# A change to a kernel

A Trainium2 kernel in raw Bass. Each change is traced through the code before it is run; then its result is given, and at the end why.

## The inputs

From the reference program:

~~~python
D_MODEL = 1024
BATCH = 1
SEQ = 1024
DEPTH = 1
N_META = 16
CHUNK = 64
GDN_HEADS = 8
GDN_DK = 128
GDN_DV = 128
GDN_CONV = 4
RET_HEADS = 4
RET_DK = 256
RET_DV = 256
D_FF = 2816
FFN_CONV = 3
ROPE_BASE = 10000.0
EPS = 1e-6
GDN_QK = GDN_HEADS * GDN_DK
GDN_V = GDN_HEADS * GDN_DV
RET_QK = RET_HEADS * RET_DK
RET_V = RET_HEADS * RET_DV
IN_WIDTHS = (GDN_QK, GDN_QK, GDN_V, GDN_V, GDN_HEADS, GDN_HEADS,
             RET_QK, RET_QK, RET_V, RET_V, D_MODEL, D_MODEL)
D_IN = sum(IN_WIDTHS)
SPLIT_IDX = tuple(int(i) for i in np.cumsum(IN_WIDTHS)[:-1])
kernel_name = 'hybrid_gdn_retention_convffn_meta'
_drawn_inputs = setup_inputs
def setup_inputs(seed: int = 0) -> dict:
    key = jax.random.key(seed)
    ks = jax.random.split(key, 16)
    f32 = jnp.float32
    nrm = lambda k, shape, s: jax.random.normal(k, shape, f32) * s
    dt = jnp.exp(jax.random.uniform(ks[6], (DEPTH, GDN_HEADS), f32, math.log(1e-3), math.log(1e-1)))
    return {
        'x': nrm(ks[0], (BATCH, SEQ, D_MODEL), 1.0),
        'meta': nrm(ks[1], (N_META, D_MODEL), 1.0),
        'norm1': 1.0 + nrm(ks[2], (DEPTH, D_MODEL), 0.02),
        'w_in': nrm(ks[3], (DEPTH, D_MODEL, D_IN), D_MODEL ** -0.5),
        'gdn_conv_w': nrm(ks[4], (DEPTH, GDN_CONV, 2 * GDN_QK + GDN_V), GDN_CONV ** -0.5),
        'gdn_a_log': jnp.log(jax.random.uniform(ks[5], (DEPTH, GDN_HEADS), f32, 1.0, 16.0)),
        'gdn_dt_bias': dt + jnp.log(-jnp.expm1(-dt)),
        'gdn_norm': 1.0 + nrm(ks[7], (DEPTH, GDN_DV), 0.02),
        'w_out': nrm(ks[8], (DEPTH, D_MODEL, D_MODEL), D_MODEL ** -0.5),
        'norm2': 1.0 + nrm(ks[9], (DEPTH, D_MODEL), 0.02),
        'w_ffn_up': nrm(ks[10], (DEPTH, D_MODEL, 2 * D_FF), D_MODEL ** -0.5),
        'ffn_conv_w': nrm(ks[11], (DEPTH, FFN_CONV, 2 * D_FF), FFN_CONV ** -0.5),
        'ffn_conv_b': nrm(ks[12], (DEPTH, 2 * D_FF), 0.02),
        'w_ffn_down': nrm(ks[13], (DEPTH, D_FF, D_MODEL), D_FF ** -0.5),
        'norm_f': 1.0 + nrm(ks[14], (D_MODEL,), 0.02),
    }
def setup_inputs(seed=0):
    import zlib
    import numpy as np
    out = dict(_drawn_inputs(seed))
    spreads = {}
    factors = {'norm1': 3.116, 'gdn_norm': 8.0, 'norm2': 10.973, 'ffn_conv_b': 22.117, 'norm_f': 23.601}
    for name, (base, spread) in spreads.items():
        noise = np.random.default_rng([zlib.crc32(name.encode()), seed]).standard_normal(out[name].shape)
        drawn = base * np.exp(spread * noise) if base else spread * noise
        out[name] = __import__('jax').numpy.asarray(drawn.astype(out[name].dtype))
    for name, factor in factors.items():
        out[name] = (out[name] * factor).astype(out[name].dtype)
    return out
~~~

## The kernel

This version passes the check below. Parts that the changes do not touch are left out, as marked.

~~~python
import math
from contextlib import ExitStack
import numpy as np
import concourse.bass as bass
from concourse import mybir
F32 = mybir.dt.float32
F32R = mybir.dt.float32r
ACT = mybir.ActivationFunctionType
ALU = mybir.AluOpType
AX = mybir.AxisListType
SB_BASE, SB_BYTES = 16512, 212832
P = 128
D = 1024
KC = D // P
# ... lines 15 to 19 left out
T = FRONT + META + SEQ
# ... lines 21 to 23 left out
N3 = T // 3
GH = 8
RH = 4
# ... lines 27 to 29 left out
GCONV = 4
FCONV = 3
EPS = 1e-6
SLOTS = 2
# ... lines 34 to 47 left out
PAR_GCONV = 0
PAR_N1 = PAR_GCONV + GCONV * 24
# ... lines 50 to 55 left out
PAR_A = PAR_FCONV
# ... lines 57 to 63 left out
C_BELOW = C_UPTO + P
C_L5 = C_BELOW + P
C_RDEC = C_L5 + 64
C_RROW = C_RDEC + RH * CH
C_RCOL = C_RROW + RH * CH
C_BLK = C_RCOL + RH
# ... lines 70 to 72 left out
BATCH = 4
NBATCH = 3
B32 = 32
INV_STEPS = 2 + 2 * (B32 - 1)
Q_EPS = EPS * P * P
def shape_constants():
    c = np.zeros((P, C_W_ALL), np.float64)
    i = np.arange(P)
    c[:, C_ID:C_ID + P] = np.eye(P)
# ... lines 82 to 84 left out
    c[:, C_BLK:C_BLK + 4] = i[:, None] // B32 == np.arange(4)[None, :]
    upto = i[:, None] <= i[None, :]
# ... lines 87 to 94 stand in the diff
        dec = np.where(upto, np.exp(np.minimum(i[None, :] - i[:, None], CH) * lg[h]), 0) * scale
        c[:, C_RDEC + CH * h:C_RDEC + CH * h + CH] = dec
        c[:, C_RROW + CH * h:C_RROW + CH * h + CH] = np.exp((i[None, :] + 1) * lg[h])
        c[:, C_RCOL + h] = np.exp((CH - 1 - i) * lg[h]) * scale
    half = HALF
    inv = (1.0 / (np.float32(10000.0) ** (np.arange(half, dtype=np.float32) / np.float32(half)))).astype(np.float32)
    pos = np.arange(META + SEQ, dtype=np.float32)
    ang = (pos[None, :] * inv[:, None]).astype(np.float32).astype(np.float64)
    rope = np.zeros((P, 2, T))
    rope[:, :, FRONT:] = np.stack([np.cos(ang), np.sin(ang)], 1)
    return c.astype(np.float32), rope.astype(np.float32)
def project_block(pe, psum, bank, wh, wl, xh, xl, k, col, n):
    for part, (w, x) in enumerate(((wh, xh), (wh, xl), (wl, xh))):
        for j in range(3):
            mm = pe.matmul(psum[:, bank + j, 0:n], w[:, k, :], x[:, k, col + n * j:col + n * j + n],
                           start=(k == 0 and part == 0), stop=(k == KC - 1 and part == 2))
    return mm
def project(pe, psum, bank, wh, wl, xh, xl, col, n, block_ready=None):
# ... lines 113 to 115 left out
        mm = project_block(pe, psum, bank, wh, wl, xh, xl, k, col, n)
    return mm
def project_two(pe, psum, wh, wl, xh, xl, col, n, block_ready, done, bank=0, by=1):
    for k in range(KC):
        pe.wait_ge(block_ready, k + 1)
        for s in range(SLOTS):
            mm = project_block(pe, psum, bank + 3 * s, wh[s], wl[s], xh, xl, k, col, n)
            if k == KC - 1:
                mm.then_inc(done, by)
def front_plan():
    plan = []
    add = plan.append
# ... lines 128 to 285 left out
def program(nc, io, sc, out):
    with ExitStack() as ctx:
# ... lines 288 to 294 left out
        def sem(name):
            return ctx.enter_context(nc.semaphore("f1_" + name))
        psum = ctx.enter_context(nc.psum_tensor("a_psum", [P, 8, 512], F32))
        arena = ctx.enter_context(nc.sbuf_tensor("arena", [P, SB_BYTES // 4], F32))
        xh = sb("xh", [P, KC, T], F32R)
        xl = sb("xl", [P, KC, T], F32R)
        w_raw = sb("w_raw", [P, KC, P])
        wh = [sb(f"w_hi{s}", [P, KC, P], F32R) for s in range(SLOTS)]
        wl = [sb(f"w_lo{s}", [P, KC, P], F32R) for s in range(SLOTS)]
        post = [sb(f"post{s}", [P, T]) for s in range(5)]
        par = sb("a_par", [P, PAR_A])
# ... lines 306 to 309 left out
        ones_r = sb("ones_r", [P, P], F32R)
# ... lines 311 to 314 left out
        ext = sb("ext", [P, 10 * 1024 + 512])
        post += [sb(f"post{s}", [P, T]) for s in (5, 6)]
        o_hi, o_lo = sb("o_hi", [P, GH, P], F32R), sb("o_lo", [P, GH, P], F32R)
# ... lines 318 to 327 left out
        raw, acc, st = post[0:2], post[2], post[3:5]
# ... lines 329 to 334 left out
        def erow(at, n=1024):
            return tile8(ext[:, at:at + n])
# ... lines 337 to 342 left out
        zero, rms = ext[:, 0:1024], ext[:, 6144:6144 + T]
        grows = ext[0:NCH * GH, 3200:3328]
        rope = ext[:, 1024:1024 + 2 * T].rearrange("p (a t) -> p a t", a=2)
        abT = y[0:2 * GH, 0:2, :].rearrange("p k t -> p (k t)")[:, 0:TW]
        rkd, rv, rqd, r_osq, r_ro, r_ost = (yrow(n) for n in range(6))
        xtmp, diag = y[:, 6, 0:256], yrow(7)
        r_in = erow(0, 3072)
        rS = ext[:, 3072:5120].rearrange("p (h a e) -> p h a e", h=RH, a=2)
        rsc = erow(5120, 512)
        mg, mk, md = (erow(0), erow(1024)), (erow(2048), erow(3072)), (brow(5), brow(6))
        comp, mb, xb, xc, xt = (ext[:, 5632 + 1024 * n:6656 + 1024 * n] for n in range(5))
# ... lines 354 to 370 stand in the diff
        stored = [sem(f"stored{s}") for s in range(2)]
        d_rope, d_conv, a_silu = (sem(n) for n in ("d_rope", "d_conv", "a_silu"))
        pe_ab, ab_step, rows_out, grow_stored = (sem(n) for n in (
            "pe_ab", "ab_step", "rows_out", "grow_stored"))
# ... lines 375 to 382 stand in the diff
            "mk_ld", "mg_ld", "m_st", "xc_ld", "q_ld", "k_ld"))
        v_ld, g_ld, m_ld, p_exp, p_q2, d_z = (sem(n) for n in ("v_ld", "g_ld", "m_ld", "p_exp", "p_q2", "d_z"))
        d_dec, a_dec, a_eg, p_qd, pe_qk, d_attn, pe_q5, d_q5, pe_r5, d_x5, pe_t6, a_x6, pe_q6, a_q6, pe_r6, d_x6 = (
            sem(n) for n in ("d_dec", "a_dec", "a_eg", "p_qd", "pe_qk", "d_attn", "pe_q5", "d_q5", "pe_r5", "d_x5",
                             "pe_t6", "a_x6", "pe_q6", "a_q6", "pe_r6", "d_x6"))
        pe_tv, d_vb, pe_tk, d_kd, pe_kS, d_R, pe_T, a_v, pe_o, a_osq, a_osh, d_osl, pe_su, d_S, pe_oss, a_oln = (
            sem(n) for n in ("pe_tv", "d_vb", "pe_tk", "d_kd", "pe_kS", "d_R", "pe_T", "a_v", "pe_o", "a_osq", "a_osh",
                             "d_osl", "pe_su", "d_S", "pe_oss", "a_oln"))
        a_oro, d_on, oa_st = (sem(n) for n in ("a_oro", "d_on", "oa_st"))
        a_sig, d_gate, o_ld, yb_ld, yb_st = (sem(n) for n in ("a_sig", "d_gate", "o_ld", "yb_ld", "yb_st"))
        h_in, y_high, y_split, h_added, squared, summed, ss_ready, rms2, x2_hi, x2_split = (sem(n) for n in (
            "h_in", "y_high", "y_split", "h_added", "squared", "summed", "ss_ready", "rms2", "x2_hi", "x2_split"))
        f_evac, conv, silu, prod, act_hi, act_lo, d_in, d_hi, d_lo, down, added = (sem(n) for n in (
            "f_evac", "conv", "silu", "prod", "act_hi", "act_lo", "d_in", "d_hi", "d_lo", "down", "added"))
        o_sqd, o_sum, o_ss, o_rms, out_d, out_st = (sem(n) for n in (
# ... lines 398 to 400 left out
        def const(at, n):
            return cst[:, at:at + n]
        ident, ones = const(C_ID, P), const(C_ONES, P)
        eps, epsq = const(C_EPS, 1), const(C_EPSQ, 1)
        def third(buf, j):
            return buf[:, N3 * j:N3 * j + N3]
        def heads(g):
            return slice(4 * g, 4 * g + 4)
        def four(bank):
            return psum[:, bank, :].rearrange("p (h c) -> p h c", c=P)
# ... lines 411 to 418 stand in the diff
            return tab.rearrange("p (o c) -> p o c", o=1)
        def col(tab):
# ... lines 421 to 423 left out
        sq, ssq, rbc = (post[0][:, 0:C_W], post[1][:, 0:C_W]), post[3][:, 0:C_W], post[4][:, 0:C_W]
        f_raw, f_acc = [x[:, 0:C_W] for x in post[0:2]], [x[:, 0:SEQ] for x in post[2:4]]
        o_sqb, o_sum2, o_sq7 = ([x[:, 512 * n:512 * n + 512] for n in range(2)] for x in post[0:3])
# ... lines 427 to 441 left out
        def _(sp):
# ... lines 443 to 450 left out
            for step in plan:
# ... lines 452 to 523 left out
                elif kind == "dl_g":
# ... lines 525 to 529 left out
                    sp.dma_start(dg.rearrange("p h c -> p (h c)"), sc["grow"][c * GH:c * GH + GH, :].rearrange(
                        "(o h) c -> o (h c)", o=1).broadcast_to((P, 1024))).then_inc(g_ld, 16)
                elif kind == "dl_a":
# ... lines 533 to 535 left out
                    elif c == 1:
                        sp.wait_ge(d_rosl, NCH)
# ... lines 538 to 542 left out
                elif kind == "dl_x":
                    c = a[0]
                    if c == 0:
# ... lines 546 to 554 stand in the diff
                        sp.wait_ge(pe_q6, c - 1)
# ... lines 556 to 562 stand in the diff
                        sp.wait_ge(pe_tv, c)
                    else:
                        stored_up_to(T_ZB - 1)
                        sp.wait_ge(d_ron, NCH)
# ... lines 567 to 616 left out
        def _(pe):
# ... lines 618 to 621 left out
            for step in plan:
                kind, a = step[0], step[1:]
                if kind == "proj":
# ... lines 625 to 630 left out
                    else:
                        pe.wait_ge(evac, 3 * T_AB - 3 if t == T_K and j < 2 else u - 1)
# ... lines 633 to 637 left out
                    mm.then_inc(units_done, 1)
                elif kind == "proj3":
                    t = a[0]
                    pe.wait_ge(w_lo, t + 1)
                    for k in range(KC):
                        if t == T_AB:
                            pe.wait_ge(x_split, KC + k + 1)
                        mm = project_block(pe, psum, 2 + 3 * (t - T_AB + 1), wh[t % 2], wl[t % 2], xh, xl, k, 0, N3)
                        if t < T_AB and k < KC - 1:
# ... lines 647 to 659 stand in the diff
                        for c in range(NCH):
                            mm = pe.transpose(psum[:, 7, c * 2 * GH:(c + 1) * 2 * GH],
                                              abT[:, c * CH:c * CH + CH], ident[0:2 * GH, 0:2 * GH])
                        mm.then_inc(pe_ab, 1)
                    elif a[0] == 1:
                        pe.wait_ge(ab_step, 12)
                        pe.matmul(psum[:, 7, 144:216], const(C_TRIU, P), gates[:, :, LOG_G], start=True, stop=True)
# ... lines 667 to 695 left out
                elif kind == "r_out":
# ... lines 697 to 699 left out
                    pe.wait_ge(d_ron, c)
                    if c:
                        pe.wait_ge(p_rqd, c + 1)
                        pe.wait_ge(d_rS, 4 * c)
# ... lines 704 to 712 left out
                    mm.then_inc(pe_ro, 1)
                elif kind == "r_ss":
# ... lines 715 to 723 stand in the diff
                    pe.wait_ge(d_rkd, c + 1)
                    if half:
                        pe.wait_ge(d_rS, 4 * c + 2)
                    for h in range(2 * half, 2 * half + 2):
# ... lines 728 to 730 left out
                        mm.then_inc(pe_rst, 1)
# ... lines 732 to 741 left out
                elif kind == "qk":
# ... lines 743 to 748 left out
                    elif c == 1:
                        pe.wait_ge(d_attn, 2)
                    else:
                        pe.wait_ge(d_ron, NCH)
                    for g in range(2):
                        for h in range(4 * g, 4 * g + 4):
                            mm = pe.matmul(four(4 + g)[:, h % 4, seen(c)], dk[c % 2][:, h, :], dq[c % 2][:, h, seen(c)],
                                           start=True, stop=True)
# ... lines 757 to 780 stand in the diff
                    for h in range(GH):
                        mm = pe.transpose(psum[0:64, 4, h * 64:h * 64 + 64], dxt[c % 2][0:64, h, 0:64],
                                          ident[0:64, 0:64])
                    mm.then_inc(pe_t6, 1)
                elif kind == "l6q":
# ... lines 786 to 792 stand in the diff
                    c = a[0]
# ... lines 794 to 801 stand in the diff
                    pe.wait_ge(v_ld, 16 * (c + 1))
                    if c:
# ... lines 804 to 807 left out
                elif kind == "tk":
# ... lines 809 to 811 left out
                    else:
                        pe.wait_ge(a_roln, NCH)
# ... lines 814 to 948 left out
        def _(act):
# ... lines 950 to 955 left out
            def split_high(t):
                act.wait_ge(*w_seen(t))
                if t >= 2:
                    act.wait_ge(units_done, 3 * (t - 2) + 3)
                act.activation(wh[t % 2][:, :, :], wr(t), ACT.Copy).then_inc(w_hi, 1)
            def y_highs(n):
# ... lines 962 to 964 left out
                act.activation(y_hi[:, n - 8, :], acc[:, 0:C_W], ACT.Copy).then_inc(y_high, 1)
            for step in plan:
                kind, a = step[0], step[1:]
                if kind == "intro":
                    table(LNEXP)
                    split_high(0)
                    act.wait_ge(params_in, 16)
                    for k in range(KC):
                        act.wait_ge(x_in[(k + 2) // 2 if k > 1 else k], 32 if k > 1 else 16)
                        act.activation(xh[:, k, :], y[:, k, :], ACT.Copy, scale=par[:, PAR_N1 + k:PAR_N1 + k + 1]
                                       ).then_inc(x_hi, 1)
# ... lines 976 to 997 stand in the diff
                elif kind == "proj":
                    t, j = a
                    u = 3 * t + j
                    act.wait_ge(units_done, u + 1)
                    src = psum[:, u % 2, 0:N3]
                    if t < T_AB:
                        if j == 0:
                            act.wait_ge(d_rope, 6 * (t // 2) - (3 if t % 2 == 0 else 1))
                        dst = third(raw[t % 2], j)
# ... lines 1007 to 1074 left out
                elif kind == "r_trv":
# ... lines 1076 to 1078 left out
                    act.wait_ge(pe_rst, 4 * c)
                    act.activation(rv.rearrange("p h c -> p (h c)"), two_banks(2), ACT.Copy).then_inc(a_rv, 1)
                elif kind == "r_out":
                    c = a[0]
# ... lines 1083 to 1090 stand in the diff
                    act.wait_ge(pe_rss, c + 1)
                    act.wait_ge(d_ron, c)
                    act.activation(r_ro[:, 0:4, :], four(6), ACT.Ln, bias=eps, scale=1.0 / 256).then_inc(a_roln, 1)
                    act.wait_ge(a_roln, c + 1)
                    act.activation(r_ro[:, 0:4, :], r_ro[:, 0:4, :], ACT.Exp, scale=-0.5).then_inc(a_roro, 1)
# ... lines 1096 to 1100 left out
                elif kind == "comp":
                    c = a[0]
                    act.wait_ge(d_m, 2 * c + 2)
                    act.wait_ge(d_tin, c // BATCH)
                    into = comp.rearrange("p (s a h) -> p s a h", s=B32, a=BATCH)
                    for b in range(4):
                        rows_ = slice(B32 * b, B32 * b + B32)
                        act.activation(into[rows_, :, c % BATCH, :], md[c % 2][rows_, :, rows_].rearrange("p h s -> p s h"),
                                       ACT.Copy).then_inc(a_comp, 1)
# ... lines 1110 to 1120 left out
                    act.wait_ge(d_dec, 2 * c + 2)
                    act.activation(at[c % 2], at[c % 2], ACT.Exp).then_inc(a_dec, 1)
# ... lines 1123 to 1135 stand in the diff
                    for g in range(2):
                        act.wait_ge(pe_T, 2 * c + g + 1)
                        act.wait_ge(pe_o, 2 * c)
                        act.wait_ge(pe_su, 2 * c)
                        act.activation(vnew[:, heads(g), :], four(6 + g), ACT.Copy).then_inc(a_v, 1)
                elif kind == "o":
                    c = a[0]
                    act.wait_ge(oa_st, 16 * c)
                    for g in range(2):
                        act.wait_ge(pe_o, 2 * c + g + 1)
                        act.activation(o_ro[:, heads(g), :], four(2 + g), ACT.Square).then_inc(a_osq, 1)
                    act.wait_ge(d_z, c + 1)
                    act.wait_ge(pe_oss, c)
                    act.activation(o_hi[:, :, :], o_sq[c % 2], ACT.Copy).then_inc(a_osh, 1)
# ... lines 1150 to 1215 left out
            def square(m, half):
                act.wait_ge(added, 8 * FT + 8 * (half - 2) + m + 1)
                into = o_sum2[half] if m == 0 else o_sq7[half] if m == KC - 1 else o_sqb[m % 2]
# ... lines 1219 to 1238 left out
        def _(dve):
            def split_low(t):
                dve.wait_ge(w_hi, t + 1)
                dve.tensor_tensor(wl[t % 2][:, :, :], wr(t), wh[t % 2][:, :, :].bitcast(F32),
                                  ALU.subtract).then_inc(w_lo, 1)
            def y_lows(n):
                dve.wait_ge(y_high, n - 7)
                dve.tensor_tensor(y_lo[:, n - 8, :], acc[:, 0:C_W], y_hi[:, n - 8, :].bitcast(F32),
                                  ALU.subtract).then_inc(y_split, 1)
            for step in plan:
                kind, a = step[0], step[1:]
# ... lines 1250 to 1255 stand in the diff
                                                 in1=xh[:, k, :].bitcast(F32), op0=ALU.mult,
# ... lines 1257 to 1266 stand in the diff
                    if i == 0:
                        dve.wait_ge(rope_in, 16)
                        dve.wait_ge(rms_ready, 4)
                        for n in range(2):
                            dve.tensor_tensor(rope[:, n, :], rope[:, n, :], rms, ALU.mult).then_inc(d_fold, 1)
                        dve.wait_ge(d_fold, 2)
                    dve.wait_ge(evac, 6 * i + 6)
                    dve.wait_ge(d_rope, 6 * i)
                    dve.tensor_tensor(acc[:, :], raw[0][:, :], cos, ALU.mult).then_inc(d_rope, 1)
                    dve.tensor_tensor(spare[0][:, :], raw[1][:, :], sin, ALU.mult).then_inc(d_rope, 1)
                    dve.tensor_tensor(spare[1][:, :], raw[0][:, :], sin, ALU.mult).then_inc(d_rope, 1)
                    dve.wait_ge(d_rope, 6 * i + 2)
                    dve.wait_ge(stored[0], 16 * i)
                    dve.tensor_tensor(st[0][:, :], acc[:, :], spare[0][:, :], ALU.subtract).then_inc(d_rope, 1)
                    dve.wait_ge(d_rope, 6 * i + 4)
                    dve.tensor_tensor(acc[:, :], raw[1][:, :], cos, ALU.mult).then_inc(d_rope, 1)
# ... lines 1283 to 1295 stand in the diff
                        dve.wait_ge(normed, k + 1)
                        dve.tensor_tensor(xl[:, k, :], y[:, k, :], xh[:, k, :].bitcast(F32),
                                          ALU.subtract).then_inc(x_split, 1)
                    dve.wait_ge(x_split, 2 * KC)
                    dve.memset(abT[:, 0:LEAD], 0.0).then_inc(x_split, 1)
                elif kind == "conv":
# ... lines 1302 to 1305 left out
                    dve.wait_ge(evac, 3 * t + 3)
# ... lines 1307 to 1316 left out
                elif kind == "ab":
# ... lines 1318 to 1337 left out
                    elif a[0] == 1:
# ... lines 1339 to 1341 left out
                        dve.tensor_tensor(gates[:, :, KDEC], psum[:, 7, 216:288].rearrange("p (c g) -> p c g", c=NCH),
                                          gcum[:, :].rearrange("p (c g) -> p c g", c=NCH),
                                          ALU.subtract).then_inc(ab_step, 1)
                elif kind == "r_sc":
# ... lines 1346 to 1348 left out
                    dve.tensor_tensor(rsc[:, :, seen(c)], four(7)[:, :, seen(c)],
                                      const(C_RDEC, RH * CH).rearrange("p (h c) -> p h c", h=RH)[:, :, seen(c)],
                                      ALU.mult).then_inc(d_rsc, 1)
                elif kind == "r_trk" and a[0] + 1 < NCH:
                    c = a[0]
                    dve.wait_ge(pe_rtk, c + 1)
                    dve.wait_ge(pe_rst, 4 * c)
                    dve.tensor_tensor(rkd.rearrange("p (h a) c -> p h (a c)", a=2),
                                      two_banks(2).rearrange("p (h c) -> p h c", h=RH),
# ... lines 1358 to 1365 stand in the diff
                    dve.wait_ge(ob_st, 16 * c)
                    dve.tensor_tensor(r_ost.rearrange("p (h e) c -> p h e c", e=2),
                                      two_banks(4).rearrange("p (h e c) -> p h e c", e=2, c=CH),
                                      r_ro[:, 0:4, :].rearrange("p h (o c) -> p h o c", o=1).broadcast_to((P, RH, 2, CH)),
                                      ALU.mult).then_inc(d_ron, 1)
                elif kind == "r_st":
                    c, half = a
                    for h in range(2 * half, 2 * half + 2):
                        keep = math.exp(CH * math.log(1.0 - 2.0 ** (-5.0 - h)))
                        s_all = rS[:, h, :, :].rearrange("p a e -> p (a e)")
                        dve.wait_ge(pe_rst, 4 * c + h + 1)
                        dve.wait_ge(pe_ro, c + 1)
                        if c == 0:
                            dve.tensor_copy(s_all, psum[:, 2 + h % 2, :]).then_inc(d_rS, 1)
# ... lines 1380 to 1424 left out
                elif kind == "dec":
# ... lines 1426 to 1431 left out
                    dve.tensor_tensor(at[c % 2], dg, col(gcum[:, c * GH:c * GH + GH]).broadcast_to((P, GH, CH)),
                                      ALU.subtract).then_inc(d_dec, 1)
                    dve.wait_ge(d_dec, 2 * c + 1)
                    dve.tensor_tensor(at[c % 2], at[c % 2], row(const(C_UPTO, P)).broadcast_to((P, GH, CH)),
                                      ALU.min).then_inc(d_dec, 1)
                elif kind == "qk":
                    c = a[0]
                    dve.wait_ge(a_dec, c + 1)
                    for g in range(2):
                        dve.wait_ge(pe_qk, 2 * c + g + 1)
                        dve.tensor_tensor(at[c % 2][:, heads(g), :], four(4 + g), at[c % 2][:, heads(g), :],
# ... lines 1443 to 1460 stand in the diff
                    dve.tensor_copy(dxt[c % 2][0:64, :, 64:128],
                                    psum[0:64, 4, :].rearrange("p (h c) -> p h c", c=64)).then_inc(d_x6, 1)
# ... lines 1463 to 1640 left out
            for m in range(KC):
                finish(1, m)
# ... lines 1643 to 1654 stand in the diff
                    c = a[0]
                    if c == 0:
# ... lines 1657 to 1662 left out
                    pool.tensor_tensor(md[c % 2], mg[c % 2], col(gcum[:, c * GH:c * GH + GH]).broadcast_to((P, GH, CH)),
                                       ALU.subtract).then_inc(p_prep, 1)
# ... lines 1665 to 1677 left out
                elif kind == "inv":
# ... lines 1679 to 1685 left out
                    for j in range(j0, j1):
# ... lines 1687 to 1693 left out
                        pool.tensor_tensor(xbv[:, j + 1:B32, 0:cols_], xbv[:, j + 1:B32, 0:cols_], prod,
                                           ALU.subtract).then_inc(p_inv, 1)
                elif kind == "expand":
                    c = a[0]
                    if c < 2:
                        pool.wait_ge(pe_ro, NCH)
                        pool.wait_ge(d_rS, 4 * (NCH - 1))
                        pool.wait_ge(d_tout, 2 * NBATCH)
# ... lines 1702 to 1715 stand in the diff
                        for n in range(2):
                            pool.wait_ge(m_st[n], 16 * (NCH // 2))
# ... lines 1718 to 1740 left out
def layer(nc, io, out):
    sc = {
        "mix": nc.dram_tensor("mix_scratch", (S_N, P, TW), F32, kind="Internal").ap(),
        "oa": nc.dram_tensor("oa_scratch", (GH, P, TW), F32, kind="Internal").ap(),
        "ob": nc.dram_tensor("ob_scratch", (GH, P, TW), F32, kind="Internal").ap(),
        "yb": nc.dram_tensor("yb_scratch", (GH, P, C_W), F32, kind="Internal").ap(),
        "grow": nc.dram_tensor("grow_scratch", (NCH * GH, P), F32, kind="Internal").ap(),
        "m": nc.dram_tensor("m_scratch", (NCH, P, GH, P), F32, kind="Internal").ap(),
        "x": nc.dram_tensor("x_scratch", (NBATCH, P, 1024), F32, kind="Internal").ap(),
        "xt": nc.dram_tensor("xt_scratch", (NBATCH, P, 1024), F32, kind="Internal").ap(),
    }
    program(nc, io, sc, out)
def layouts(inputs):
    def tiles(w, starts, narrow=None):
        blocks = w.reshape(KC, P, -1)
# ... lines 1756 to 1764 left out
    par = np.concatenate([a["gdn_conv_w"][0].reshape(GCONV * 24, P).T, a["norm1"][0].reshape(KC, P).T,
# ... lines 1766 to 1791 left out
~~~

## The check

Each version is built for the chip and then run in the instruction-level simulator with its race detector on. The run must end, and the outputs must be finite and agree with the reference within bounds. A version can fail by a data race, a semaphore race, a deadlock, NaN or inf, wrong values, a read of memory that it has not written, or a refusal by the build. The simulator fills memory that was never written with NaN and refuses most reads of bytes that still belong to an earlier tile.

## Change 1, to the kernel above

~~~diff
--- before.py
+++ after.py
@@ -87,8 +87,7 @@
     c[:, C_TRIU:C_TRIU + P] = upto
     c[:, C_UPTO:C_UPTO + P] = np.where(upto, 0, -1e30)
     c[:, C_BELOW:C_BELOW + P] = np.where(i[None, :] < i[:, None], 0, 1e30)
-    odd = np.array([m for m in range(P) if (m // B32) % 2])
-    c[:, C_L5:C_L5 + 64] = -1.0 * (i[:, None] // B32 == odd[None, :] // B32 - 1)
+    c[:, C_L5:C_L5 + 64] = -1.0 * (i[:, None] // B32 == i[None, 0:64] // B32)
     lg = np.log(1.0 - 2.0 ** (-5.0 - np.arange(RH)))
     scale = (2 * HALF) ** -0.5
     for h in range(RH):
@@ -354,17 +353,18 @@
         mbv, xbv = (x.rearrange("p (a b) -> p a b", a=B32) for x in (mb, xb))
         dk, dq, dv, dg, at = (yrow(0), yrow(1)), (yrow(2), yrow(3)), yrow(4), yrow(5), (yrow(6), yrow(7))
         o_sq, o_ro = (brow(5), brow(4)), brow(6)
-        dm, dx, dxt = erow(0), erow(1024), (erow(2048), erow(3072))
+        dm5, dm6, dxe, dx, dxt = ext[:, 0:512], ext[64:128, 512:1024], ext[:, 1024:1536], ext[0:64, 1536:2048], (erow(2048), erow(3072))
+        dm5, dm6, dxe, dx = (x.rearrange("p (h c) -> p h c", c=64) for x in (dm5, dm6, dxe, dx))
         vb, kd = (erow(4096), erow(5120)), (erow(6144), erow(7168))
         vnew, S = erow(8192), erow(9216)
-        dQ = ext[:, 10240:10752].rearrange("p (h c) -> p h c", c=64)
+        dQ = ext[0:64, 10240:10752].rearrange("p (h c) -> p h c", c=64)
         dxc = [cst[:, C_RDEC + 512 * n:C_RDEC + 512 * n + 512].rearrange("p (a h s) -> p a h s", a=2, h=GH)
                for n in range(2)]
         consts_in, params_in, rope_in, zero_set, zero_done = (sem(n) for n in (
             "consts_in", "params_in", "rope_in", "zero_set", "zero_done"))
         x_in = [sem(f"x_in{n}") for n in range(5)]
-        a_xsq, p_xss, pe_xss, rms_ready, normed, x_hi, x_split = (sem(n) for n in (
-            "a_xsq", "p_xss", "pe_xss", "rms_ready", "normed", "x_hi", "x_split"))
+        a_xsq, d_xss, pe_xss, rms_ready, normed, x_hi, x_split = (sem(n) for n in (
+            "a_xsq", "d_xss", "pe_xss", "rms_ready", "normed", "x_hi", "x_split"))
         w_in = [sem(f"w_in{s}") for s in range(3)]
         w_hi, w_lo, units_done, evac, pe_x15, d_fold = (sem(n) for n in (
             "w_hi", "w_lo", "units_done", "evac", "pe_x15", "d_fold"))
@@ -375,8 +375,8 @@
         r_ld, p_rqd, pe_rsc, d_rsc, pe_rtk, pe_rtv, d_rkd, a_rv, pe_ro, a_rosq, a_rosh, d_rosl = (sem(n) for n in (
             "r_ld", "p_rqd", "pe_rsc", "d_rsc", "pe_rtk", "pe_rtv", "d_rkd", "a_rv", "pe_ro", "a_rosq", "a_rosh",
             "d_rosl"))
-        pe_rss, a_roln, a_roro, d_ron, ob_st, pe_rst, d_rS = (sem(n) for n in (
-            "pe_rss", "a_roln", "a_roro", "d_ron", "ob_st", "pe_rst", "d_rS"))
+        pe_rss, a_roln, a_roro, d_ron, ob_st, pe_rst, d_rS, d_rosum = (sem(n) for n in (
+            "pe_rss", "a_roln", "a_roro", "d_ron", "ob_st", "pe_rst", "d_rS", "d_rosum"))
         p_prep, a_dn, pe_kk, d_nk, d_m, a_nk, a_comp, d_tin, p_inv, d_tout, x_st = (sem(n) for n in (
             "p_prep", "a_dn", "pe_kk", "d_nk", "d_m", "a_nk", "a_comp", "d_tin", "p_inv", "d_tout", "x_st"))
         mk_ld, mg_ld, m_st, xc_ld, q_ld, k_ld = ([sem(f"{n}{s}") for s in range(2)] for n in (
@@ -411,8 +411,6 @@
         XSS = ((0, 0, 20, 532), (1, 0, 532, 1044), (2, 348, 0, 20))
         def two_banks(bank):
             return psum[:, bank:bank + 2, :].rearrange("p b c -> p (b c)")
-        def odd32(x, g):
-            return x[:, heads(g), :].rearrange("p h (n t b) -> p (h n) t b", t=2, b=B32)[:, :, 1, :]
         def seen(c):
             return slice(CH - B32, CH) if c == 0 else slice(0, CH)
         def row(tab):
@@ -546,9 +544,10 @@
                         sp.wait_ge(x_st, 32 * NBATCH)
                     if c >= 2:
                         sp.wait_ge(p_exp, 2 * c - 3)
-                    for n, name in enumerate(("x", "xt")):
-                        sp.dma_start(dxc[c % 2][:, n, :, :], sc[name][c // BATCH, :, 256 * (c % BATCH):256 * (c % BATCH) + 256]
-                                     ).then_inc(xc_ld[c % 2], 16)
+                    cols = slice(256 * (c % BATCH), 256 * (c % BATCH) + 256)
+                    sp.dma_start(dxc[c % 2][0:64, 0, :, :], sc["x"][c // BATCH, :, cols].rearrange(
+                        "(n t s) c -> t n s c", t=2, s=B32)[0]).then_inc(xc_ld[c % 2], 16)
+                    sp.dma_start(dxc[c % 2][:, 1, :, :], sc["xt"][c // BATCH, :, cols]).then_inc(xc_ld[c % 2], 16)
                 elif kind == "dl_m":
                     c = a[0]
                     if c > 1:
@@ -556,7 +555,9 @@
                     else:
                         for n in range(2):
                             sp.wait_ge(m_st[n], 16 * (NCH // 2))
-                    sp.dma_start(dm, sc["m"][c]).then_inc(m_ld, 16)
+                    sp.dma_start(dm5.rearrange("p h (n b) -> p (h n) b", b=B32), sc["m"][c].rearrange(
+                        "p h (n t b) -> p t (h n) b", t=2, b=B32)[:, 0, :, :]).then_inc(m_ld, 16)
+                    sp.dma_start(dm6[:, :, :], sc["m"][c][64:128, :, 0:64]).then_inc(m_ld, 16)
                 elif kind == "dl_v":
                     c = a[0]
                     if c:
@@ -647,13 +648,25 @@
                             mm.then_inc(pe_x15, 1)
                     mm.then_inc(units_done, 3)
                 elif kind == "intro":
-                    pe.wait_ge(w_lo, 2)
-                    project_two(pe, psum, wh, wl, xh, xl, 0, N3, x_split, units_done, 2, 3)
+                    pe.wait_ge(w_lo, 1)
+                    def first_two(s, ks):
+                        for k in ks:
+                            pe.wait_ge(x_split, k + 1)
+                            mm = project_block(pe, psum, 2 + 3 * s, wh[s], wl[s], xh, xl, k, 0, N3)
+                            if k == KC - 1:
+                                mm.then_inc(units_done, 3)
+                    for k in range(KC // 2):
+                        first_two(0, (k,))
+                        if k == 0:
+                            pe.wait_ge(w_lo, 2)
+                        first_two(1, (k,))
+                    first_two(0, range(KC // 2, KC))
                     pe.wait_ge(consts_in, 16)
-                    pe.wait_ge(p_xss, KC - 1)
+                    pe.wait_ge(d_xss, KC - 1)
                     for bank, at0, c0, c1 in XSS:
                         mm = pe.matmul(psum[:, bank, at0:at0 + c1 - c0], ones, post[4][:, c0:c1], start=True, stop=True)
                     mm.then_inc(pe_xss, 1)
+                    first_two(1, range(KC // 2, KC))
                 elif kind == "ab":
                     if a[0] == 0:
                         pe.wait_ge(evac, 3 * T_AB + 3)
@@ -715,9 +728,8 @@
                     c = a[0]
                     pe.wait_ge(d_rosl, c + 1)
                     pe.wait_ge(a_roln, c)
-                    for n, (buf, e) in enumerate(((o_hi, 0), (o_hi, 1), (o_lo, 0), (o_lo, 1))):
-                        mm = pe.matmul(psum[:, 6, :], ones_r[:, :], buf[:, e::2, :], start=(n == 0), stop=(n == 3))
-                    mm.then_inc(pe_rss, 1)
+                    pe.matmul(psum[:, 6, :], ones_r[:, :], o_hi[:, 0:4, :], start=True, stop=False)
+                    pe.matmul(psum[:, 6, :], ones_r[:, :], o_lo[:, 0:4, :], start=False, stop=True).then_inc(pe_rss, 1)
                 elif kind == "r_st":
                     c, half = a
                     pe.wait_ge(a_rv, c + 1)
@@ -757,24 +769,21 @@
                         mm.then_inc(pe_qk, 1)
                 elif kind == "l5q":
                     c = a[0]
-                    pe.wait_ge(m_ld, 16 * c)
+                    pe.wait_ge(m_ld, 32 * c)
                     pe.wait_ge(p_exp, 2 * c)
-                    for g in range(2):
-                        pe.wait_ge(d_attn, 2 * c + g + 1)
-                        for h in range(4 * g, 4 * g + 4):
-                            rhs = dxt[c % 2][:, h, :].rearrange("p (n t b) -> p n t b", t=2, b=B32)[:, :, 1, :]
-                            out = psum[:, 4 + g, (h % 4) * 64:(h % 4) * 64 + 64].rearrange("p (n b) -> p n b", b=B32)
-                            mm = pe.matmul(out, dm[:, h, :], rhs, start=True, stop=True)
-                        mm.then_inc(pe_q5, 1)
+                    pe.wait_ge(d_attn, 2 * c + 2)
+                    for h in range(GH):
+                        odd = dxt[c % 2][:, h, :].rearrange("p (n t b) -> p t n b", t=2, b=B32)[:, 1, :, :]
+                        out = psum[0:64, 4, h * 64:h * 64 + 64].rearrange("p (n b) -> p n b", b=B32)
+                        mm = pe.matmul(out, dm5[:, h, :], odd, start=True, stop=True)
+                    mm.then_inc(pe_q5, 1)
                 elif kind == "l5r":
                     c = a[0]
                     pe.wait_ge(p_exp, 2 * c + 1)
-                    for g in range(2):
-                        pe.wait_ge(d_q5, 2 * c + g - 1)
-                        for h in range(4 * g, 4 * g + 4):
-                            mm = pe.matmul(psum[:, 4 + g, 256 + (h % 4) * 64:256 + (h % 4) * 64 + 64], dx[:, h, :],
-                                           dQ[:, h, :], start=True, stop=True)
-                        mm.then_inc(pe_r5, 1)
+                    pe.wait_ge(d_q5, c)
+                    for h in range(GH):
+                        mm = pe.matmul(psum[0:64, 5, h * 64:h * 64 + 64], dxe[0:64, h, :], dQ[:, h, :], start=True, stop=True)
+                    mm.then_inc(pe_r5, 1)
                 elif kind == "l6t":
                     c = a[0]
                     pe.wait_ge(d_x5, 2 * c)
@@ -786,7 +795,7 @@
                     c = a[0]
                     pe.wait_ge(d_x5, 2 * c)
                     for h in range(GH):
-                        mm = pe.matmul(psum[0:64, 5, h * 64:h * 64 + 64], dm[64:128, h, 0:64],
+                        mm = pe.matmul(psum[0:64, 5, h * 64:h * 64 + 64], dm6[:, h, :],
                                        dxt[c % 2][64:128, h, 64:128], start=True, stop=True)
                     mm.then_inc(pe_q6, 1)
                 elif kind == "l6r":
@@ -794,8 +803,7 @@
                     pe.wait_ge(a_x6, c)
                     pe.wait_ge(a_q6, c)
                     for h in range(GH):
-                        mm = pe.matmul(psum[0:64, 4, h * 64:h * 64 + 64], dx[0:64, h, 0:64], dQ[0:64, h, :], start=True,
-                                       stop=True)
+                        mm = pe.matmul(psum[0:64, 4, h * 64:h * 64 + 64], dx[:, h, :], dQ[:, h, :], start=True, stop=True)
                     mm.then_inc(pe_r6, 1)
                 elif kind == "tv":
                     c = a[0]
@@ -976,22 +984,24 @@
                         if k == 0:
                             split_high(1)
                         if k >= 4:
-                            act.wait_ge(p_xss, k - 4 if k > 4 else 1)
+                            act.wait_ge(d_xss, k - 4 if k > 4 else 1)
                         act.activation(post[k % 4][:, :], y[:, k, :], ACT.Square).then_inc(a_xsq, 1)
                     act.wait_ge(consts_in, 16)
                     act.activation(ones_r[:, :], ones, ACT.Copy)
+                    split_high(2)
+                    def first_two(s):
+                        act.wait_ge(units_done, 3 * s + 3)
+                        act.activation(raw[s][:, :].rearrange("p (b c) -> p b c", b=3),
+                                       psum[:, 2 + 3 * s:5 + 3 * s, 0:N3], ACT.Copy).then_inc(evac, 3)
+                    act.wait_ge(d_xss, KC - 1)
+                    first_two(0)
                     act.wait_ge(pe_xss, 1)
                     for bank, at0, c0, c1 in XSS:
                         act.activation(rms[:, c0:c1], psum[:, bank, at0:at0 + c1 - c0], ACT.Ln, bias=eps,
                                        scale=1.0 / D).then_inc(rms_ready, 1)
                     act.wait_ge(rms_ready, 3)
                     act.activation(rms, rms, ACT.Exp, scale=-0.5).then_inc(rms_ready, 1)
-                    split_high(2)
-                    act.wait_ge(p_xss, KC - 1)
-                    for s in range(2):
-                        act.wait_ge(units_done, 3 * s + 3)
-                        act.activation(raw[s][:, :].rearrange("p (b c) -> p b c", b=3),
-                                       psum[:, 2 + 3 * s:5 + 3 * s, 0:N3], ACT.Copy).then_inc(evac, 3)
+                    first_two(1)
                 elif kind == "split":
                     if a[0] >= 3:
                         split_high(a[0])
@@ -1083,8 +1093,8 @@
                     act.wait_ge(pe_ro, c + 1)
                     act.wait_ge(pe_rss, c)
                     act.activation(r_osq.rearrange("p h c -> p (h c)"), two_banks(4), ACT.Square).then_inc(a_rosq, 1)
-                    act.wait_ge(a_rosq, c + 1)
-                    act.activation(o_hi[:, :, :], r_osq, ACT.Copy).then_inc(a_rosh, 1)
+                    act.wait_ge(d_rosum, c + 1)
+                    act.activation(o_hi[:, 0:4, :], r_osq[:, 0::2, :], ACT.Copy).then_inc(a_rosh, 1)
                 elif kind == "r_ss":
                     c = a[0]
                     table(LNEXP)
@@ -1123,13 +1133,13 @@
                 elif kind == "l6t":
                     c = a[0]
                     act.wait_ge(pe_t6, c)
-                    act.activation(dx[0:64, :, 0:64], psum[0:64, 4, :].rearrange("p (h c) -> p h c", c=64),
+                    act.activation(dx[:, :, :], psum[0:64, 4, :].rearrange("p (h c) -> p h c", c=64),
                                    ACT.Copy).then_inc(a_x6, 1)
                 elif kind == "l6q":
                     c = a[0]
                     act.wait_ge(pe_q6, c)
-                    act.wait_ge(pe_r5, 2 * c)
-                    act.activation(dQ[0:64, :, :], psum[0:64, 5, :].rearrange("p (h c) -> p h c", c=64), ACT.Copy,
+                    act.wait_ge(pe_r5, c)
+                    act.activation(dQ[:, :, :], psum[0:64, 5, :].rearrange("p (h c) -> p h c", c=64), ACT.Copy,
                                    scale=-1.0).then_inc(a_q6, 1)
                 elif kind == "tr":
                     c = a[0]
@@ -1250,6 +1260,12 @@
                 if kind == "intro":
                     split_low(0)
                     dve.wait_ge(params_in, 16)
+                    def sum_squares(k):
+                        dve.wait_ge(a_xsq, k + 1)
+                        if k > 1:
+                            dve.wait_ge(d_xss, k - 1)
+                        dve.tensor_tensor(post[4][:, :], post[4][:, :] if k > 1 else post[0][:, :], post[k % 4][:, :],
+                                          ALU.add).then_inc(d_xss, 1)
                     for k in range(KC):
                         dve.wait_ge(x_hi, k + 1)
                         dve.scalar_tensor_tensor(out=xl[:, k, :], in0=y[:, k, :], scalar=par[:, PAR_N1 + k:PAR_N1 + k + 1],
@@ -1257,10 +1273,20 @@
                                                  op1=ALU.subtract).then_inc(x_split, 1)
                         if k == 0:
                             split_low(1)
+                        if k > 1:
+                            sum_squares(k - 1)
+                    sum_squares(KC - 1)
                     split_low(2)
                 elif kind == "split":
                     if a[0] >= 3:
                         split_low(a[0])
+                    if a[0] in (5, 7, 9, 11):
+                        for k in range(a[0] - 5, a[0] - 3):
+                            dve.wait_ge(x_split, k + 1)
+                            dve.wait_ge(a_xsq, k + 1)
+                            dve.scalar_tensor_tensor(out=y[:, k, :], in0=y[:, k, :],
+                                                     scalar=par[:, PAR_N1 + k:PAR_N1 + k + 1], in1=rms, op0=ALU.mult,
+                                                     op1=ALU.mult).then_inc(normed, 1)
                 elif kind == "rope":
                     i = a[0]
                     cos, sin = rope[:, 0, :], rope[:, 1, :]
@@ -1283,13 +1309,6 @@
                     dve.wait_ge(d_rope, 6 * i + 5)
                     dve.wait_ge(stored[1], 16 * i)
                     dve.tensor_tensor(st[1][:, :], acc[:, :], spare[1][:, :], ALU.add).then_inc(d_rope, 1)
-                    if i in (1, 2):
-                        for k in range(4 * i - 4, 4 * i):
-                            dve.wait_ge(x_split, k + 1)
-                            dve.wait_ge(a_xsq, k + 1)
-                            dve.scalar_tensor_tensor(out=y[:, k, :], in0=y[:, k, :],
-                                                     scalar=par[:, PAR_N1 + k:PAR_N1 + k + 1], in1=rms, op0=ALU.mult,
-                                                     op1=ALU.mult).then_inc(normed, 1)
                 elif kind == "proj3" and a[0] < T_AB:
                     for k in range(KC):
                         dve.wait_ge(x_hi, KC + k + 1)
@@ -1358,8 +1377,11 @@
                                       col(const(C_RCOL, RH)).broadcast_to((P, RH, 256)), ALU.mult).then_inc(d_rkd, 1)
                 elif kind == "r_out":
                     c = a[0]
+                    dve.wait_ge(a_rosq, c + 1)
+                    dve.tensor_tensor(r_osq[:, 0::2, :], r_osq[:, 0::2, :], r_osq[:, 1::2, :], ALU.add).then_inc(d_rosum, 1)
                     dve.wait_ge(a_rosh, c + 1)
-                    dve.tensor_tensor(o_lo[:, :, :], r_osq, o_hi[:, :, :].bitcast(F32), ALU.subtract).then_inc(d_rosl, 1)
+                    dve.tensor_tensor(o_lo[:, 0:4, :], r_osq[:, 0::2, :], o_hi[:, 0:4, :].bitcast(F32),
+                                      ALU.subtract).then_inc(d_rosl, 1)
                 elif kind == "r_ss":
                     c = a[0]
                     dve.wait_ge(a_roro, c + 1)
@@ -1443,18 +1465,17 @@
                                           ALU.mult).then_inc(d_attn, 1)
                 elif kind == "l5q":
                     c = a[0]
-                    for g in range(2):
-                        dve.wait_ge(pe_q5, 2 * c + g - 1)
-                        dve.wait_ge(pe_r6, c - 1)
-                        dve.tensor_tensor(dQ[:, heads(g), :], psum[:, 4 + g, 0:256].rearrange("p (h c) -> p h c", h=4),
-                                          row(const(C_L5, 64)).broadcast_to((P, 4, 64)), ALU.mult).then_inc(d_q5, 1)
+                    dve.wait_ge(pe_q5, c)
+                    dve.wait_ge(pe_r6, c - 1)
+                    dve.tensor_tensor(dQ[:, :, :], psum[0:64, 4, :].rearrange("p (h c) -> p h c", c=64),
+                                      row(const(C_L5, 64)[0:64, :]).broadcast_to((64, GH, 64)), ALU.mult).then_inc(d_q5, 1)
                 elif kind == "l5r":
                     c = a[0]
-                    for g in range(2):
-                        dve.wait_ge(pe_r5, 2 * c + g - 1)
-                        dve.tensor_tensor(odd32(dxt[c % 2], g), odd32(dxt[c % 2], g),
-                                          psum[:, 4 + g, 256:512].rearrange("p (n b) -> p n b", b=B32),
-                                          ALU.add).then_inc(d_x5, 1)
+                    dve.wait_ge(pe_r5, c)
+                    for n in range(2):
+                        dve.tensor_copy(dxt[c % 2][64 * n:64 * n + B32, :, 64 * n + B32:64 * n + 64],
+                                        psum[B32 * n:B32 * n + B32, 5, :].rearrange("p (h n c) -> p h n c", n=2, c=B32)[:, :, n, :]
+                                        ).then_inc(d_x5, 1)
                 elif kind == "l6r":
                     c = a[0]
                     dve.wait_ge(pe_r6, c)
@@ -1643,12 +1664,6 @@
         @block.gpsimd
         def _(pool):
             pool.memset(zero, 0.0).then_inc(zero_set, 1)
-            for k in range(1, KC):
-                pool.wait_ge(a_xsq, k + 1)
-                if k > 1:
-                    pool.wait_ge(p_xss, k - 1)
-                pool.tensor_tensor(post[4][:, :], post[4][:, :] if k > 1 else post[0][:, :], post[k % 4][:, :],
-                                   ALU.add).then_inc(p_xss, 1)
             for step in plan:
                 kind, a = step[0], step[1:]
                 if kind == "m_load":
@@ -1702,14 +1717,14 @@
                     else:
                         pool.wait_ge(pe_T, 2 * (c - 1))
                     pool.wait_ge(xc_ld[c % 2], 32 * (c // 2 + 1))
-                    for n, into in ((1, dxt[c % 2]), (0, dx)) if c else ((1, dxt[0]),):
+                    for n, into, blocks in ((1, dxt[c % 2], 4), (0, dxe, 2)) if c else ((1, dxt[0], 4),):
                         if n == 0:
-                            pool.wait_ge(pe_r6, c - 1)
+                            pool.wait_ge(pe_r5, c - 1)
                         pool.tensor_tensor(into.rearrange("p h (b s) -> p h b s", s=B32),
                                            dxc[c % 2][:, n, :, :].rearrange("p h (o s) -> p h o s", o=1).broadcast_to(
-                                               (P, GH, 4, B32)),
-                                           const(C_BLK, 4).rearrange("p (o b e) -> p o b e", o=1, e=1).broadcast_to(
-                                               (P, GH, 4, B32)), ALU.mult).then_inc(p_exp, 1)
+                                               (P, GH, blocks, B32)),
+                                           const(C_BLK, blocks).rearrange("p (o b e) -> p o b e", o=1, e=1).broadcast_to(
+                                               (P, GH, blocks, B32)), ALU.mult).then_inc(p_exp, 1)
                 elif kind == "qk":
                     c = a[0]
                     if c == 0:
~~~

### Trace

1. The hunks in diff order.
 - `C_L5` becomes a block-equality mask.
 - `dm`, `dx` split into `dm5`, `dm6`, `dxe`, `dx`; `dQ` shrinks to 64 partitions.
 - `p_xss` becomes `d_xss`; `d_rosum` is added; `odd32` goes.
 - SP: the `x` load takes even blocks into 64 partitions; the `m` load becomes two DMAs.
 - PE intro: slots 0 and 1 are split around the `XSS` matmuls (banks 0, 1, 2).
 - PE: `r_ss` on four rows, `l5q` in bank 4, `l5r` in bank 5, `l6q`, `l6r` on new views.
 - ACT: intro evacuation order, `r_out`, `l6t`, `l6q`.
 - DVE: `sum_squares` taken over from Pool, `normed` moved into `split`, `r_out`, `l5q`, `l5r`.
 - Pool: square sums removed; `expand` writes `dxe`.

2. Level 5 algebra. `dm5[k,h,32n+b]` holds M[k,64n+b]. The matmul with the odd columns of `dxt` gives 64 partitions of even columns q against 64 odd columns j. The wanted pairs have q//32 == j//32, negated, which the new `C_L5` gives. Then `dxe[0:64]` has row 32n+s from source row 64n+s, as `"(n t s) c -> t n s c"` with `[0]` selects, and `C_BLK` columns 0 and 1 place it diagonally. The copy sends rows 32n..32n+31, block n, to `dxt[64n:64n+32, :, 64n+32:64n+64]`. For n=1 that is rows 64..95, columns 96..127. Those cells were zeros from `expand`, so a copy equals the old add. The values hold.

3. Level 5 and 6 counts. `m_ld` gains 32 per c from c=1, and the wait is `32 * c`: c=1 gives 32, c=2 gives 64. `p_exp` is 1 after c=0, then 2c and 2c+1. `pe_q5`, `d_q5`, `pe_r5` rise by one, with waits of c. `d_x5` rises by two, with waits of `2 * c`. `expand` at c waits `pe_r5, c - 1` before rewriting `dxe`, last read by `l5r` of c-1. `dQ` is guarded by `pe_r6, c - 1` on DVE and `pe_r5, c` on ACT. `dx` is rewritten after `pe_t6, c`; the chain DVE `pe_r6, c - 1`, `d_q5`, `pe_r5`, `d_x5`, `pe_t6` puts that after `l6r` of c-1. Bank 4 is rewritten by `l6t` after `d_q5`; bank 5 by `l6q` after `d_x5, 2 * c`. All close.

4. Are bytes read that nobody wrote? Pool multiplies all 128 partitions of `dxc[..][:, 0]`, while the DMA fills only 0:64. The rest lies in `cst` at `C_RDEC` and `C_RROW`, which `shape_constants` fills on all rows, so the bytes are finite and written. `dm6` starts at partition 64, like its partner `dxt[64:128, h, 64:128]`. Closed.

5. Is the `x` DMA legal? The destination is [64, 8, 32], the source [2, 32, 256]. Element counts agree at 16384. The partition split is on the DRAM side, where the Trainium skill's DMA page puts such blocking; its warning concerns an SBUF pattern stepping partitions in a later dim, and dim 0 of the destination carries all 64. The old load already paired [128, 8, 32] with [128, 256]. Whether the builder would split the SBUF side is not visible, so a small doubt stays.

6. `r_out`. ACT squares, DVE adds odd rows into even rows after `a_rosq, c + 1`, ACT waits `d_rosum, c + 1` and writes `o_hi[:, 0:4]`, and DVE waits `a_rosh`. `r_osq` is rewritten only after `pe_rss, c`, which follows `d_rosl`. The two matmuls are 512 columns wide, with start and stop right. Closed.

7. `sum_squares`. DVE at k=2 runs `sum_squares(1)` after `a_xsq` 2. ACT at k=4 waits `d_xss` 1, at k=6 it waits 2, at k=7 it waits 3. `post[3]` is reused at k=7 and was read by sum 3, count 3. The last count is 7 = KC-1. No cycle: all that sum k-1 needs of ACT stands ahead of ACT's wait for it.

8. `normed`. Splits 5, 7, 9, 11 cover k = 0-1, 2-3, 4-5, 6-7. They read `rms`, whose `rms_ready, 4` wait stands in rope 0. The order of split 5 and rope 0 lies in the left-out plan and cannot be settled.

9. PE intro accumulation. Slot 0 uses banks 2-4, slot 1 banks 5-7. Slot 0 runs k=0..3 interleaved, then 4..7, then `units_done` 3. The `XSS` matmuls start groups in banks 0, 1, 2. Does `start=True` in bank 2 clear open bits? Slot 0 is complete and slot 1 is open only in 5-7, so no sum is lost. `w_lo` 2 is awaited before slot 1 starts, and DVE reaches `split_low(1)` after k=0. `split_high(2)` needs `units_done` 3, which PE gives before `XSS`. No deadlock.

10. ACT intro against PE. ACT does `act.wait_ge(d_xss, KC - 1)`, `first_two(0)`, with `act.wait_ge(units_done, 3 * s + 3)`, i.e. 3, and reads `psum[:, 2:5, 0:N3]`, thus bank 2 columns 0..347. Only afterwards comes `act.wait_ge(pe_xss, 1)`. PE, after giving `units_done` 3, waits `consts_in` and `d_xss` 7 and writes bank 2 columns 348..367 from entry `(2, 348, 0, 20)`. What keeps the two apart?

11. Candidate edges. PE waits neither `evac` nor anything else ACT gives after `first_two(0)`. `d_xss` 7 comes from DVE `sum_squares(7)`, which depends on `a_xsq` 8, before ACT's read. `consts_in` is a DMA. In the other direction, ACT has `units_done` 3, raised before `XSS`, and no `pe_xss`. So the read and the write both become ready at the same two events and remain unordered. In the old order `first_two` came after `pe_xss, 1`, which was that edge.

12. Does disjointness of columns save it? The Trainium skill's PSUM page states that a TensorE write and a ScalarE read in one bank and quadrant collide even at disjoint columns, and that bank × quadrant must be guarded. Both cover all 128 partitions. Bank 2 is the third matmul in `XSS`, so in time it may miss the start of the ACT copy, but that is luck of timing. The later `Ln` reads wait `pe_xss`, and `first_two(1, ...)` writes only banks 5-7, so those are clean.

13. Weighing. The level 5 rewrite, the counts and the square sums close. The fault left is bank 2: PE's 20-column `XSS` write against ACT's evacuation of slot 0, with no ordering on any schedule. The bytes are disjoint, so a detector that compares only bytes would let it through; that, the unseen plan order and the DMA shape are the uncertainties. The forecast is a PSUM bank conflict in the intro.

Verdict before the run: it fails with a data race (chance of passing: 40 in 100).

### Result

The version failed with a data race.

~~~text
PsumBankConflict: PSUM bank conflict (core 0): Activation READ(a_psum) and the earlier PE WRITE(a_psum) both use PSUM bank 2, partitions 0-31, and nothing orders them: the earlier instruction is PE instruction #111 and engine Activation is only synchronized with PE instructions through #108.
Prior Instruction I-1018 :  PE Matmult out=[dt.float32@a_psum_set+1372:[[4096, 128], [1, 20]]] in=[dt.float32@post4_60_set:[[1044, 128], [1, 20]], dt.float32@a_cst_63_set+128:[[1738, 128], [1, 128]]] start_tensor_calc=True stop_tensor_calc=True tile_size=(128, 128) tile_position=(0, 0)  update:S[f1_pe_xss]++1
Current Instruction I-14617 : ACT Activation out=[dt.float32@post0_56_set:[[1044, 128], [1, 1044]]] in=[dt.float32@a_psum_set+1024:[[4096, 128], [512, 3], [1, 348]], 0, 1, 0] func=ActivationFunctionType.Copy  update:S[f1_evac]+=3
~~~

## Trying a fix

Steps 10 to 13 found this. PE #111 is the bank 2 entry of `XSS`; ACT knows PE through #108, the `units_done` 3 matmul, since 72 + 36 = 108. PE needs `evac` 3 before `XSS`; waiting there keeps slot 0's early evacuation.

~~~diff
--- before.py
+++ after.py
@@ -664,4 +664,5 @@
                     pe.wait_ge(consts_in, 16)
                     pe.wait_ge(d_xss, KC - 1)
+                    pe.wait_ge(evac, 3)
                     for bank, at0, c0, c1 in XSS:
                         mm = pe.matmul(psum[:, bank, at0:at0 + c1 - c0], ones, post[4][:, c0:c1], start=True, stop=True)
~~~

`evac` 3 comes from ACT's complete read of banks 2 to 4, which needs only `units_done` 3 and `d_xss` 7, so no cycle shows. The next `evac` increment follows `pe_xss`, hence follows this wait. Banks 0 and 1 stay guarded by unit 6's wait for `rms_ready` 3. The open risks are `normed` reading `rms` in split 5 with an unseen plan order, and the new load patterns, which this conflict may have hidden. Chance of passing: 73 in 100.

The patched version passed the check.

The run confirms that PE's wait for `evac` 3 orders the pair; the patched version was not run on a chip. It cures the fault, and gives up overlap of all three `XSS` matmuls with slot 0's evacuation; only the bank 2 entry needs it. The forecast's "needs only" is false: `split_high(2)` with `act.wait_ge(*w_seen(t))` comes before the read too. Its claim about unit 6 rests on left-out lines.

## Why change 1 failed

The deciding rule, from the message and the Trainium skill's PSUM page, is that two engines need an order by bank and quadrant, not by byte. Before the change, both evacuations followed `act.wait_ge(pe_xss, 1)`. On a chip, harm needs the two accesses to overlap in time: the page measured `PSUM_COLLISION` and wrong read data. How often this kernel would overlap was not run.

The trace in hindsight. Steps 10 to 12 decided it. Step 11 has one false sentence: the read and the write do not become ready at the same two events. Both also need `consts_in`, and ACT's read comes after `split_high(2)` with its wait on `w_seen(t)` as well. The conclusion that the two are unordered holds. The recounts agree: `d_xss` waits of 1, 2 and 3 at k = 4, 6 and 7, `m_ld` 16 + 16 per chunk, and 16384 elements on each side of the `x` load. The result settles the doubt in step 13: the detector compares banks, not only bytes. Step 5's DMA shape and step 8's order of `split` and rope 0, which rested on left-out plan lines, stand unchanged in the patched version, so the check accepts both.

To carry over. When an evacuation of PSUM is moved ahead of a semaphore wait, list every matmul which that wait covered and compare banks and quadrants, not columns: a small result parked in the spare columns of an accumulator's bank must still be ordered, before or after, against a reader on another engine that touches the same bank and quadrant.
